# A change to a kernel

A Trainium2 kernel in raw Bass. Each change is traced through the code before it is run; then its result is given, and at the end why.

## The inputs

From the reference program:

~~~python
D_MODEL = 2048
BATCH = 1
SEQ = 256
DEPTH = 1
CHUNK = 64
N_META = 16
CONV_WIDTH = D_MODEL // 2
CONV_GROUPS = 8
CONV_KERNEL = 31
HEAD_DIM = 128
N_DELTA_HEADS = (D_MODEL // 2) // HEAD_DIM
DELTA_WIDTH = N_DELTA_HEADS * HEAD_DIM
SHORT_CONV = 4
MIX_WIDTH = CONV_WIDTH + DELTA_WIDTH
N_GROUPS = 4
EXPERTS_PER_GROUP = 8
N_EXPERTS = N_GROUPS * EXPERTS_PER_GROUP
TOP_K = 2
D_EXPERT = 512
EPS = 1e-6
IN_COLS = 2 * CONV_WIDTH + 4 * DELTA_WIDTH + 2 * N_DELTA_HEADS
kernel_name = 'hybrid_conformer_deltanet_hmoe'
_drawn_inputs = setup_inputs
def setup_inputs(seed: int = 0) -> dict:
    key = jax.random.key(seed)
    ks = jax.random.split(key, 24)
    f32 = jnp.float32
    def nrm(k, shape, scale):
        return jax.random.normal(k, shape, f32) * scale
    dt = jnp.exp(jax.random.uniform(ks[9], (DEPTH, N_DELTA_HEADS), f32, math.log(1e-3), math.log(1e-1)))
    return {
        'x': nrm(ks[0], (BATCH, SEQ, D_MODEL), 1.0),
        'meta': nrm(ks[1], (N_META, D_MODEL), 1.0),
        'attn_norm': 1.0 + nrm(ks[2], (DEPTH, D_MODEL), 0.02),
        'w_in': nrm(ks[3], (DEPTH, D_MODEL, IN_COLS), D_MODEL ** -0.5),
        'conv_dw_w': nrm(ks[4], (DEPTH, CONV_KERNEL, CONV_WIDTH), CONV_KERNEL ** -0.5),
        'conv_dw_b': nrm(ks[5], (DEPTH, CONV_WIDTH), 0.02),
        'conv_ln_g': 1.0 + nrm(ks[6], (DEPTH, CONV_WIDTH), 0.02),
        'conv_ln_b': nrm(ks[7], (DEPTH, CONV_WIDTH), 0.02),
        'short_conv_w': nrm(ks[8], (DEPTH, SHORT_CONV, 3 * DELTA_WIDTH), SHORT_CONV ** -0.5),
        'a_log': jnp.log(jax.random.uniform(ks[10], (DEPTH, N_DELTA_HEADS), f32, 1.0, 16.0)),
        'dt_bias': dt + jnp.log(-jnp.expm1(-dt)),
        'delta_norm_g': 1.0 + nrm(ks[11], (DEPTH, HEAD_DIM), 0.02),
        'w_out': nrm(ks[12], (DEPTH, MIX_WIDTH, D_MODEL), MIX_WIDTH ** -0.5),
        'ffn_norm': 1.0 + nrm(ks[13], (DEPTH, D_MODEL), 0.02),
        'w_group': nrm(ks[14], (DEPTH, D_MODEL, N_GROUPS), D_MODEL ** -0.5),
        'b_group': nrm(ks[15], (DEPTH, N_GROUPS), 0.01),
        'w_router': nrm(ks[16], (DEPTH, D_MODEL, N_EXPERTS), D_MODEL ** -0.5),
        'b_router': nrm(ks[17], (DEPTH, N_EXPERTS), 0.01),
        'w_gate': nrm(ks[18], (DEPTH, N_EXPERTS, D_MODEL, D_EXPERT), D_MODEL ** -0.5),
        'w_up': nrm(ks[19], (DEPTH, N_EXPERTS, D_MODEL, D_EXPERT), D_MODEL ** -0.5),
        'w_down': nrm(ks[20], (DEPTH, N_EXPERTS, D_EXPERT, D_MODEL), D_EXPERT ** -0.5),
        'final_norm': 1.0 + nrm(ks[21], (D_MODEL,), 0.02),
    }
def setup_inputs(seed=0):
    import zlib
    import numpy as np
    out = dict(_drawn_inputs(seed))
    spreads = {}
    factors = {'attn_norm': 3.403,
     'conv_ln_g': 12.531,
     'conv_ln_b': 24.536,
     'delta_norm_g': 3.714,
     'ffn_norm': 2.875,
     'b_group': 177.141,
     'b_router': 5.294,
     'final_norm': 21.144,
     'conv_dw_b': 3.368}
    for name, (base, spread) in spreads.items():
        noise = np.random.default_rng([zlib.crc32(name.encode()), seed]).standard_normal(out[name].shape)
        drawn = base * np.exp(spread * noise) if base else spread * noise
        out[name] = jnp.asarray(drawn.astype(out[name].dtype))
    for name, factor in factors.items():
        out[name] = (out[name] * factor).astype(out[name].dtype)
    return out
~~~

## The kernel

This version passes the check below. Parts that the changes do not touch are left out, as marked.

~~~python
from contextlib import ExitStack
import concourse.bass as bass
import numpy as np
from concourse import mybir
F32 = mybir.dt.float32
I32 = mybir.dt.int32
U32 = mybir.dt.uint32
ALU = mybir.AluOpType
ACT = mybir.ActivationFunctionType
AX = mybir.AxisListType.X
P = 128
D = 2048
KD = D // P
META = 16
SEQ = 256
TT = SEQ // P
T = META + SEQ
# ... lines 18 to 36 left out
HISTORY = TAPS - 1 - META
C_ID, C_UP, C_LOW, C_SUP, C_ONE, C_I64, C_I32 = 0, 128, 256, 384, 512, 640, 768
C_END = 800
LEVELS = [1, 2, 4, 8, 16, 32, 64]
CHUNKS = [(0, META), (META, P), (META + P, P)]
GROUPS = [(c, hh) for hh in range(2) for c in range(3)]
def shape_constants():
    i, j = np.arange(P)[:, None], np.arange(P)[None, :]
    cst = np.zeros((P, C_END), np.float32)
    cst[:, C_ID:C_ID + P] = i == j
    cst[:, C_UP:C_UP + P] = i <= j
    cst[:, C_LOW:C_LOW + P] = i > j
    cst[:, C_SUP:C_SUP + P] = i < j
    cst[:, C_ONE:C_ONE + P] = 1
    cst[:, C_I64:C_I64 + P] = j % CAP
    cst[:, C_I32:C_I32 + NE] = np.arange(NE)
    masks = np.zeros((P, len(LEVELS), P), np.float32)
    for n, b in enumerate(LEVELS):
        masks[:, n] = (i // (2 * b) == j // (2 * b)) & (i // b % 2 == 1) & (j // b % 2 == 0)
    return cst, masks.reshape(P, -1)
# ... lines 57 to 70 left out
def delta_counts(engine):
    at, n = {}, 0
    for g in GROUPS:
        for e in delta_events(engine, g[0]):
            n += 1
            at[(g, e)] = n
    return at
PE_AT, ACT_AT, DVE_AT, POOL_AT = (delta_counts(e) for e in ("pe", "act", "dve", "pool"))
FIRST_COLUMN = {"a": 0, "b": CW, "c": 2 * CW, "z": 2 * CW + QKV * P}
BLOCKS = [("b", 0), ("a", 0)] + [("c", o + 4 * hh) for hh in range(2) for o in (8, 16, 0)] + \
    [("b", 4), ("a", 4), ("z", 0), ("z", 4)]
def tile_order():
    tiles, b = [], 0
# ... lines 84 to 90 stand in the diff
            b += 1
    return tiles
TILES = tile_order()
LAST_C = [max(n for n, tl in enumerate(TILES) if tl[0] == "c" and tl[1] % 8 // 4 == hh) for hh in range(2)]
C_ORDER = [tl[1] for tl in TILES if tl[0] == "c"]
TILES_THROUGH = [1 + max(n for n, tl in enumerate(TILES) if tl[2] == b) for b in range(len(BLOCKS))]
# ... lines 97 to 103 stand in the diff
    q, half = 0, -1
    for c, hh in GROUPS:
        if hh != half:
            q, half = max(q, 4 * (LAST_C[hh] + 1) + 2), hh
        for event in delta_events("pe", c):
            if q < len(slots):
                slots[q] = True
            q += 1 + PAUSE_AFTER.get(event, 0)
    return [slots[i:i + 4] for i in range(0, len(slots), 4)]
# ... lines 113 to 118 stand in the diff
                  a_log, dt_bias, delta_norm_g, w_out, ffn_norm, w_group, b_group, w_router, b_router,
                  w_gate, w_up, w_down, final_norm, cst_in, masks_in, out):
    with ExitStack() as ctx:
        def sb(name, cols, dt=F32):
            return ctx.enter_context(nc.sbuf_tensor(name, [P, cols], dt))
        def sem(name):
            return ctx.enter_context(nc.semaphore(name))
        ring = sb("ring", SLOTS * SLOT)
        region_h = sb("region_h", 4096)
        region_u = sb("region_u", KD * T)
# ... lines 129 to 131 left out
        cst = sb("cst", C_END)
        masks = sb("masks", len(LEVELS) * P)
        cols = sb("cols", 57 + 96 + 248)
        rows = sb("rows", 4 * P)
        w_ba = sb("w_ba", KD * 16)
        w_rt = sb("w_rt", KD * 36)
        g_ffn_pm = sb("g_ffn_pm", KD)
# ... lines 139 to 141 left out
        small = sb("small", 416)
        rounds_i = sb("rounds_i", 2, I32)
        idx_u = sb("idx_u", 32, U32)
        banks = [ctx.enter_context(nc.psum_tensor(f"bank{i}", [P, BANK], F32))[:, :] for i in range(8)]
# ... lines 146 to 151 left out
        ident, upper, lower = cst[:, C_ID:C_ID + P], cst[:, C_UP:C_UP + P], cst[:, C_LOW:C_LOW + P]
        supper, ones = cst[:, C_SUP:C_SUP + P], cst[:, C_ONE:C_ONE + P]
        mask3 = masks[:, :].rearrange("p (l n) -> p l n", n=P)
        g_attn, g_ffn, g_delta = cols[:, 0:16], cols[:, 16:32], cols[:, 32:33]
        short_w = cols[:, 57:153].rearrange("p (j c) -> p j c", c=QKV)
        dw_w = cols[:, 153:401].rearrange("p (j c) -> p j c", c=8)
        x_in = region_q[:, 0:4096].rearrange("p (t n) -> p t n", t=TT)
        m_in = region_m[0:META, 0:D]
        junk = region_u[:, 0:D]
        uT = region_u[:, 0:KD * T].rearrange("p (k t) -> p k t", t=T)
# ... lines 162 to 164 left out
        def temp(n, base=region_h):
# ... lines 166 to 171 left out
        h_res = region_h[:, :].rearrange("p (t n) -> p t n", t=TT)
        un = region_u[:, 0:4096].rearrange("p (t n) -> p t n", t=TT)
# ... lines 174 to 177 left out
        lgT = rows[0:36, 0:SEQ]
# ... lines 179 to 184 left out
        sel_g = region_m[:, 0:256].rearrange("p (t n) -> p t n", t=TT)
        sel_w = region_m[:, 256:512].rearrange("p (t n) -> p t n", t=TT)
        sel_wT = region_m[:, 512:768]
        fin_rows = rows[0:KD, 2 * P:3 * P]
        junk2 = region_m[:, 768:2816]
        ssq = small[:, 0:3]
        rstd = small[:, 3:6]
        ba_tok = small[:, 8:56].rearrange("p (c n) -> p c n", c=3)
        beta = small[:, 56:80].rearrange("p (c n) -> p c n", c=3)
        gdec = small[:, 80:104].rearrange("p (c n) -> p c n", c=3)
        ta = small[:, 104:128].rearrange("p (c n) -> p c n", c=3)
        tb = small[:, 128:152].rearrange("p (c n) -> p c n", c=3)
        ea = small[:, 152:160]
        egs = small[:, 160:232].rearrange("p (c n) -> p c n", c=3)
        kk, rk, qq, rq = (small[:, 232 + 4 * i:236 + 4 * i] for i in range(4))
# ... lines 200 to 206 stand in the diff
        gi = small[:, 104:120].rearrange("p (t n) -> p t n", t=TT)
        goh = small[:, 120:128].rearrange("p (t n) -> p t n", t=TT)
        gneg = small[:, 128:136].rearrange("p (t n) -> p t n", t=TT)
        gex = small[:, 136:144].rearrange("p (t n) -> p t n", t=TT)
        pg = small[:, 144:146]
        ngm = small[:, 146:148]
        es = small[:, 148:212].rearrange("p (t n) -> p t n", t=TT)
        ev = small[:, 212:228].rearrange("p (t n) -> p t n", t=TT)
        ei = small[:, 228:244].rearrange("p (t n) -> p t n", t=TT)
        dv = small[:, 244:246]
        ex = small[:, 246:248]
        w1 = small[:, 248:250]
        w2 = small[:, 250:252]
        oh1 = small[:, 252:316].rearrange("p (t n) -> p t n", t=TT)
        oh2 = small[:, 316:380].rearrange("p (t n) -> p t n", t=TT)
        cmx = small[:, 380:381]
        rnd = small[:, 381:384]
        ssh = small[:, 384:386]
        rsh = small[:, 386:388]
        idx3 = idx_u[:, :].rearrange("p (a t n) -> p a t n", a=2, t=TT)
        rank3 = masks[:, 0:TT * NE].rearrange("p (t n) -> p t n", t=TT)
        comb3 = masks[:, TT * NE:2 * TT * NE].rearrange("p (t n) -> p t n", t=TT)
        slot_full = [sem(f"slot_full{s}") for s in range(SLOTS)]
        slot_free = [sem(f"slot_free{s}") for s in range(SLOTS)]
# ... lines 231 to 237 stand in the diff
        out_stored = sem("out_stored")
        zeroed = sem("zeroed")
        rstd_ready = sem("rstd_ready")
        extra_full = [sem(f"extra_full{i}") for i in range(4)]
        a_full = [sem(f"a_full{i}") for i in range(2)]
# ... lines 243 to 247 left out
        x_normed = sem("x_normed")
        x_squared = sem("x_squared")
        warm_zeroed = sem("warm_zeroed")
        x_turned = sem("x_turned")
        ut_dve = sem("ut_dve")
        ut_act = sem("ut_act")
        cols_turned = sem("cols_turned")
        cols_ready = sem("cols_ready")
# ... lines 256 to 263 left out
        tile_read0 = sem("tile_read0")
        tile_read1 = sem("tile_read1")
# ... lines 266 to 312 left out
        class Order:
            def __init__(self, eng, s):
                self.eng, self.s, self.n, self.base = eng, s, 0, 0
            def then(self, ins):
                ins.then_inc(self.s, 1)
                self.n += 1
                return ins
            def settle(self):
                self.eng.wait_ge(self.s, self.base + self.n)
        def b4(ap, n=P):
            return ap.unsqueeze(2).to_broadcast([ap.shape[0], 4, n])
        def m4(ap):
            return ap.unsqueeze(1).to_broadcast([ap.shape[0], 4, ap.shape[1]])
        bk = [b_[:, :].rearrange("p (h n) -> p h n", h=4) for b_ in banks]
        lnh = small[:, 388:389]
        ssp = small[:, 392:396]
        ssq4 = small[:, 396:400]
# ... lines 330 to 336 left out
        out_v = out[0].rearrange("(t p) n -> p t n", p=P)
        def read_rounds(eng):
            eng.wait_ge(plan_ready, 1)
            return eng.value_load(rounds_i[0:1, 0:1], min_val=1, max_val=SEQ // CAP)
        @block.sync
# ... lines 342 to 352 stand in the diff
                     (w_rt3[:, :, 0:NG], w_group[0].rearrange("(k p) n -> p k n", p=P)),
                     (w_rt3[:, :, NG:], w_router[0].rearrange("(k p) n -> p k n", p=P)),
# ... lines 355 to 365 stand in the diff
                    if b >= 3 and g < 3:
                        sp.wait_ge(slot_free[s], b // 3)
                    elif b >= 3:
                        sp.wait_ge(tile_done, TILES_THROUGH[b - 3])
                    c0 = FIRST_COLUMN[BLOCKS[b][0]] + P * BLOCKS[b][1]
                    sp.dma_start(slot[s].rearrange("p (k n) -> p k n", k=4),
                                 w_in_v[:, 4 * g:4 * g + 4, c0:c0 + 512]).then_inc(slot_full[s], 16)
            for n, k in enumerate(K_ORDER):
                if n >= SLOTS:
                    if n == KD - 1:
                        sp.wait_ge(conv_tap, 8 * TAPS)
                    else:
                        sp.wait_ge(delta_pe, PE_AT[(GROUPS[-1], "back")])
                    sp.dma_start(w_slots[n], w_out_v[k]).then_inc(extra_full[n - SLOTS], 16)
                    continue
                if n % 4 < 3:
                    sp.wait_ge(slot_free[n], len(BLOCKS) // 3)
                else:
                    sp.wait_ge(tile_done, TILES_THROUGH[len(BLOCKS) - 3 + n // 4])
                sp.dma_start(w_slots[n], w_out_v[k]).then_inc(slot_full[n], 16)
            sp.wait_ge(delta_dve, DVE_AT[(GROUPS[-1], "back")])
            sp.dma_start(h_res, x_v).then_inc(h_loaded, 16)
            def expert_of(view, e, ahead, half):
                return view[ahead + e, half] if isinstance(e, int) else view[ahead:NE, half][e]
            def load_a(e, ahead, u, x_):
                if isinstance(u, int) and u + ahead < 2:
                    for s in (0, 1, 2, 3):
                        sp.wait_ge(slot_free[8 * x_ + s], FREED[8 * x_ + s])
                else:
                    sp.wait_ge(a_free, u + ahead - 1)
                sp.dma_start(half_a[x_][0], expert_of(gate_v, e, ahead, 0)).then_inc(a_full[x_], 16)
                sp.dma_start(half_a[x_][1], expert_of(up_v, e, ahead, 0)).then_inc(a_full[x_], 16)
            def load_b(e, ahead, u):
                if isinstance(u, int) and u + ahead == 0:
                    for s in (4, 5, 6, 7):
                        sp.wait_ge(slot_free[s], FREED[s])
                else:
                    sp.wait_ge(gu_done, u + ahead)
                sp.dma_start(half_b[0], expert_of(gate_v, e, ahead, 1)).then_inc(b_full, 16)
                sp.dma_start(half_b[1], expert_of(up_v, e, ahead, 1)).then_inc(b_full, 16)
            def load_d(e, ahead, u):
                if isinstance(u, int) and u + ahead == 0:
                    sp.wait_ge(out_done, 4 * TT)
                else:
                    sp.wait_ge(down_done, u + ahead)
                for i in (1, 0):
                    sp.dma_start(down_w[i], expert_of(down_v, e, ahead, i)).then_inc(d_full[i], 16)
# ... lines 413 to 432 left out
            with sp.Fori(2, NE - 3, 2) as e:
                stream(e, e)
            last_pair_of(NE - 2)
            rounds = read_rounds(sp)
            with sp.If(rounds > 1):
                with sp.Fori(1, rounds) as r:
# ... lines 439 to 441 left out
                    with sp.Fori(0, NE - 3, 2) as e:
                        stream(e, r * NE + e)
                    last_pair_of(r * NE + NE - 2)
            for i in range(2 * TT):
                sp.wait_ge(fin_dve, i + 1)
                v = slice(D // 2 * (i % 2), D // 2 * (i % 2 + 1))
                sp.dma_start(out_v[:, i // 2, v], un[:, i // 2, v]).then_inc(out_stored, 16)
            sp.wait_ge(out_stored, 16 * 2 * TT)
        @block.tensor
        def _(pe):
            mm, tr = nc.tensor.matmul, nc.tensor.transpose
# ... lines 453 to 476 stand in the diff
                    last = mm(banks[4][0:16, 0:T], w_ba[:, 16 * k:16 * (k + 1)], uT[:, k, :], start=k == 0, stop=k == KD - 1)
                last.then_inc(ba_done, 1)
            def gate_turns():
                pe.wait_ge(ba_copied, 1)
                for c, (t0, m) in enumerate(CHUNKS):
                    last = tr(banks[5][0:m, 16 * c:16 * (c + 1)], baT[:, t0:t0 + m], ident[0:16, 0:16])
                last.then_inc(ba_turned, 1)
            def decay_sums():
                pe.wait_ge(gate_dve, 6)
                for c, (t0, m) in enumerate(CHUNKS):
                    o = 24 * c
                    mm(banks[6][0:m, o:o + 8], upper[0:m, 0:m], gdec[0:m, c, :], start=True, stop=True)
                    mm(banks[6][0:m, o + 8:o + 16], lower[0:m, 0:m], gdec[0:m, c, :], start=True, stop=True)
                    last = mm(banks[6][:, o + 16:o + 24], ones[0:m, :], gdec[0:m, c, :], start=True, stop=True)
                last.then_inc(gsum_done, 1)
            def project(n, b, j, width):
                if n >= 2:
# ... lines 494 to 499 stand in the diff
                                  uT[:, 4 * g + k, T - width:T], start=g == k == 0, stop=g == k == 3)
                    if g == 3:
                        last.then_inc(tile_done, 1)
                    elif j == 3:
                        last.then_inc(slot_free[s], 1)
                    yield
            def delta():
                pe.wait_ge(gexp_ready, 9)
                prev = None
                for g in GROUPS:
# ... lines 510 to 517 left out
                    for j, h in heads:
                        tr(bk[2][0:m, j, :], k_(h), ident)
                        tr(bk[3][0:m, j, :], v_(h), ident)
                        if c:
                            tr(bk[4][0:m, j, :], q_(h), ident)
                        last = mm(bk[5][0:m, j, 0:m], k_(h), k_(h), start=True, stop=True)
# ... lines 524 to 527 left out
                    for j, h in heads:
                        last = mm(bk[6][0:m, j, 0:m], ug[0:m, j, 0:m], lower[0:m, 0:m], start=True, stop=True)
                    if c:
                        mm(banks[7][0:m, :], lower[0:m, 0:m], ug[0:m, :, 0:m], start=True, stop=True)
                        for j, h in heads:
                            last = mm(bk[2][0:m, j, 0:m], k_(h), q_(h), start=True, stop=True)
# ... lines 534 to 536 left out
                    for j, h in heads:
                        last = tr(bk[3][0:m, j, 0:m], lmask[0][0:m, j, 0:m], ident[0:m, 0:m])
                    if c:
                        pe.wait_ge(delta_dve, DVE_AT[(g, "att")])
                        for j, h in heads:
                            mm(bk[5][:, j, :], k_(h), state[:, h, :], start=True, stop=True)
                            last = mm(bk[2][:, j, :], q_(h), state[:, h, :], start=True, stop=True)
                    last.then_inc(delta_pe, 1)
                    yield
                    for v in range(1, n_levels(c)):
                        pe.wait_ge(delta_pool, POOL_AT[(g, f"mask{v}")])
                        pe.wait_ge(delta_dve, DVE_AT[(g, "lvl0" if v == 1 else f"b{v - 1}")])
                        for j, h in heads:
                            last = mm(bk[3][0:m, j, 0:m], lmask[v % 2][0:m, j, 0:m], y_inv[0:m, j, 0:m],
# ... lines 551 to 554 left out
                        for j, h in heads:
                            last = mm(bk[4][0:m, j, 0:m], x_inv[0:m, j, 0:m], scratch[0:m, j, 0:m], start=True, stop=True)
                            if v < n_levels(c) - 1:
                                last = mm(bk[6][0:m, j, 0:m], scratch[0:m, j, 0:m], x_inv[0:m, j, 0:m],
# ... lines 559 to 562 left out
                    for j, h in heads:
                        last = mm(bk[7][0:m, j, :], y_inv[0:m, j, 0:m], r_tok[0:m, j, :], start=True, stop=True)
# ... lines 565 to 568 left out
                    for j, h in heads:
                        if c < 2:
                            last = mm(bk[6][:, j, :], k_tok[0:m, j, :], w_tok[0:m, j, :], start=True, stop=True)
                        if c:
                            last = mm(bk[4][:, j, :], att[0:m, j, 0:m], w_tok[0:m, j, :], start=True, stop=True)
                    last.then_inc(delta_pe, 1)
                    yield
                    if c:
                        pe.wait_ge(delta_dve, DVE_AT[(g, "scale")])
                        for j, h in heads:
                            last = tr(bk[3][:, j, :], o_tok[:, j, :], ident)
                        last.then_inc(delta_pe, 1)
                        yield
                    prev = g
            steps = delta()
            for n, (kind, _, b, j) in enumerate(TILES):
# ... lines 585 to 590 stand in the diff
                    gate_turns()
                if n == 14:
                    decay_sums()
            for _ in steps:
                pass
            def project_out(t, chunks, quarters=range(4)):
                for n_k in chunks:
# ... lines 598 to 604 left out
                    for q in quarters:
                        last = mm(banks[4 * t + q], mixT[:, k, P * t:P * (t + 1)], w_slots[n_k][:, BANK * q:BANK * (q + 1)],
                                  start=n_k == 0, stop=n_k == KD - 1)
                        if n_k == KD - 1:
# ... lines 609 to 612 left out
            def router(t):
                for g in range(4):
# ... lines 615 to 618 left out
                    for k in range(4):
                        last = tr(banks[g % 2][:, P * k:P * (k + 1)], h_res[:, t, P * (4 * g + k):P * (4 * g + k + 1)], ident)
# ... lines 621 to 625 left out
                    for k in range(4):
                        kk_ = 4 * g + k
                        last = mm(banks[2][0:36, P * t:P * (t + 1)], w_rt[:, 36 * kk_:36 * (kk_ + 1)], uTf[g % 2][:, k, :],
                                  start=kk_ == 0, stop=kk_ == KD - 1)
                    last.then_inc(logit_part, 1)
                    yield
                mm(banks[2][0:36, 400:401], ident[:, 0:36], ident[:, 0:1], start=True, stop=True).then_inc(logits_done, 1)
                pe.wait_ge(logits_copied, t + 1)
                tr(banks[3][:, 36 * t:36 * (t + 1)], lgT[:, P * t:P * (t + 1)], ident[0:36, 0:36]).then_inc(logits_turned, 1)
                yield
            for q, tile_read in enumerate((tile_read0, tile_read1)):
# ... lines 637 to 642 left out
            for i in range(4):
                pe.wait_ge(conv_tap, 2 * TAPS * (i + 1))
                mm(banks[4 + i], ones, mixT[:, 2 * i:2 * i + 2, :], start=True, stop=True).then_inc(ln_pe, 1)
            for _ in project_out(0, range(4, SQUARES_AFTER)):
                pass
            for i in range(4):
                pe.wait_ge(ln_act, i + 1)
                mm(banks[4 + i], ones, ln_sq[i], start=True, stop=True).then_inc(ln_pe, 1)
# ... lines 651 to 667 left out
            pe.wait_ge(route_dve, TT)
# ... lines 669 to 673 left out
            mm(ranks[:, 2 * NE:], ones, oh1[:, 1, :], start=False, stop=True).then_inc(ranks_done, 1)
# ... lines 675 to 735 left out
            def scatter(p):
# ... lines 737 to 739 left out
                for i in range(8):
                    if i >= 2:
                        pe.wait_ge(scatter_read, 8 * p + i - 1)
                    mm(banks[7 if i % 2 else 2], sel_wT[:, P * (i // 4):P * (i // 4 + 1)],
# ... lines 744 to 758 left out
            def one_round(r):
                first = isinstance(r, int)
                gather(r * PAIRS)
                if first:
# ... lines 763 to 775 left out
            for k in range(KD):
                c0 = P * (k % 4)
                last = mm(banks[(0, 1, 5, 6)[k // 4]][:, c0:c0 + P], ident[0:KD, k:k + 1].to_broadcast([KD, P]), fin_rows,
# ... lines 779 to 781 left out
        def _(act):
            act_fn = nc.scalar.activation
            own = Order(act, order_act)
            def ln_exp_table():
                act.preload_act_table_set("natural_log_exp_and_others")
            ln_exp_table()
            def rstd_of(i, m):
                own.then(act_fn(lnt[0:m, i:i + 1], ssq[0:m, i:i + 1], ACT.Ln, bias=EPS, scale=1.0 / D))
# ... lines 790 to 819 stand in the diff
                act.wait_ge(tile_done, n + 1)
                if i == 0:
                    act.wait_ge(zeroed, 3)
                act_fn(raw[:, C_ORDER[i], SHORT - 1:], banks[n % 2][:, 0:T], ACT.Copy).then_inc(
                    (tile_read0, tile_read1)[n % 2], 1)
# ... lines 825 to 828 left out
            def gate_logits():
# ... lines 830 to 832 left out
                act.wait_ge(later_loaded, 16 * N_LATER)
# ... lines 834 to 836 left out
            def decays():
                act.wait_ge(gsum_done, 1)
                for c, (_, m) in enumerate(CHUNKS):
                    for at, n_ in ((0, m), (8, m), (16, P)):
                        act_fn(egs[0:n_, c, at:at + 8], banks[6][0:n_, 24 * c + at:24 * c + at + 8], ACT.Exp
                               ).then_inc(gexp_ready, 1)
            def delta():
                for g in GROUPS:
# ... lines 845 to 847 left out
                    act_fn(k_tok[0:m], bk[2][0:m], ACT.Copy)
                    act_fn(r_tok[0:m], bk[3][0:m], ACT.Copy)
                    last = act_fn(scratch[0:m], bk[2][0:m], ACT.Square)
                    if c:
                        last = act_fn(x_inv[0:m], bk[4][0:m], ACT.Square)
# ... lines 853 to 855 left out
                    own.then(act_fn(lnt[0:m], kk[0:m], ACT.Ln, bias=EPS))
                    if c:
                        own.then(act_fn(lnq[0:m], qq[0:m], ACT.Ln, bias=EPS))
                    own.settle()
                    own.then(act_fn(rk[0:m], lnt[0:m], ACT.Exp, scale=-0.5))
                    if c:
                        own.then(act_fn(rq[0:m], lnq[0:m], ACT.Exp, scale=-0.5))
                        own.then(act_fn(rq2[0:m], lnq[0:m], ACT.Exp, scale=-1.0))
# ... lines 864 to 869 left out
                    for v in range(1, n_levels(c)):
                        act.wait_ge(delta_pe, PE_AT[(g, f"a{v}")])
                        act_fn(scratch[0:m, :, 0:m], bk[3][0:m, :, 0:m], ACT.Copy).then_inc(delta_act, 1)
# ... lines 873 to 875 left out
                    act_fn(w_tok[0:m], bk[7][0:m], ACT.Copy).then_inc(delta_act, 1)
# ... lines 877 to 893 left out
            for n, (kind, j, _, _) in enumerate(TILES):
# ... lines 895 to 908 left out
                elif kind == "b":
                    gate(n, kind, m_gate).then_inc((tile_read0, tile_read1)[n % 2], 1)
# ... lines 911 to 917 left out
            for i in range(4):
                act.wait_ge(ln_dve, i + 1)
                act_fn(ln_sq[i], mixT[:, 2 * i:2 * i + 2, :], ACT.Square).then_inc(ln_act, 1)
# ... lines 921 to 930 left out
            for t in range(TT):
# ... lines 932 to 942 left out
                act_fn(lgT[:, P * t:P * (t + 1)], banks[2][0:36, P * t:P * (t + 1)], ACT.Copy).then_inc(logits_copied, 1)
# ... lines 944 to 957 left out
            def take_weights(p):
                act.wait_ge(selw_turned, p + 1)
                act_fn(sel_wT, banks[7][:, 0:SEQ], ACT.Copy).then_inc(selw_ready, 1)
            def take_y(u, x_):
                act.wait_ge(down_done, u + 1)
                for v in range(2):
                    c0 = 1024 * v + BANK
                    last = act_fn(ypair[CAP * x_:CAP * (x_ + 1), c0:c0 + BANK], banks[4][CAP * v:CAP * (v + 1), :], ACT.Copy)
# ... lines 966 to 992 left out
            for t in range(TT):
                for q in range(4):
                    act.wait_ge(scatter_read, first_added + 4 * t + q)
                    v = slice(BANK * q, BANK * (q + 1))
                    own.then(act_fn(junk2[:, v], h_res[:, t, v], ACT.Square, accum_out=ssp[:, q:q + 1]))
                own.settle()
                own.then(act_fn(ssq4, ssp, ACT.Copy, accum_out=ssh[:, t:t + 1]))
                own.settle()
                own.then(act_fn(lnh, ssh[:, t:t + 1], ACT.Ln, bias=EPS, scale=1.0 / D))
                own.settle()
                act_fn(rsh[:, t:t + 1], lnh, ACT.Exp, scale=-0.5).then_inc(fin_act, 1)
        @block.vector
        def _(dve):
            tt, ts, stt = dve.tensor_tensor, dve.tensor_scalar, dve.scalar_tensor_tensor
            own = Order(dve, order_dve)
# ... lines 1008 to 1034 stand in the diff
                dve.wait_ge(later_loaded, 16 * N_LATER)
                dve.tensor_copy(ba_tok[0:META, 0, :], banks[5][0:META, 0:16])
                step(dve.tensor_copy(ba_tok[:, 1:3, :], banks[5][:, 16:48].rearrange("p (c n) -> p c n", c=2)))
                dtb3 = dt_b[:, :].unsqueeze(1).to_broadcast([P, 3, NH])
                tt(tb[:, :, :], ba_tok[:, :, NH:], dtb3, ALU.add).then_inc(gate_dve, 1)
                dve.wait_ge(gate_dve, 1)
                stt(out=ta[:, :, :], in0=tb[:, :, :], scalar=-1.0, in1=tb[:, :, :], op0=ALU.mult, op1=ALU.max)
                ts(gdec[:, :, :], tb[:, :, :], 0.0, None, ALU.max).then_inc(gate_dve, 1)
                dve.wait_ge(gate_act, 4)
                tt(gdec[:, :, :], gdec[:, :, :], ta[:, :, :], ALU.add).then_inc(gate_dve, 1)
                dve.wait_ge(gate_dve, 3)
                stt(out=gdec[:, :, :], in0=gdec[:, :, :], scalar=-1.0, in1=ea.unsqueeze(1).to_broadcast([P, 3, NH]),
                    op0=ALU.mult, op1=ALU.mult).then_inc(gate_dve, 1)
                ts(beta[:, :, :], beta[:, :, :], 1.0, None, ALU.add).then_inc(gate_dve, 1)
                dve.wait_ge(gate_dve, 5)
                dve.reciprocal(beta[:, :, :], beta[:, :, :]).then_inc(gate_dve, 1)
            def short_conv(n, i):
                ch = C_ORDER[i]
                acc = conv_acc[:, T * (i % 2):T * (i % 2 + 1)]
                dve.wait_ge((tile_read0, tile_read1)[n % 2], n // 2 + 1)
                if i >= 2:
                    dve.wait_ge(silu_done, i - 1)
                step(ts(acc, raw[:, ch, 0:T], short_w[:, 0, ch:ch + 1], None, ALU.mult))
                for j in range(1, SHORT):
                    ins = stt(out=acc, in0=raw[:, ch, j:j + T], scalar=short_w[:, j, ch:ch + 1], in1=acc,
# ... lines 1060 to 1064 left out
            def delta():
                dve.wait_ge(gexp_ready, 9)
                for g in GROUPS:
# ... lines 1068 to 1072 left out
                    tt(ug[0:m, :, 0:m], m4(upper[0:m, 0:m]), b4(gdec[0:m, c, hs4], m), ALU.mult)
# ... lines 1074 to 1080 left out
                    own.then(tt(decay[0:m, :, 0:m], decay[0:m, :, 0:m], bk[5][0:m, :, 0:m], ALU.mult))
                    own.then(tt(coef_b[0:m], beta[0:m, c, hs4], rk[0:m], ALU.mult))
                    if c:
                        tt(coef_a[0:m], e_up, rk[0:m], ALU.mult)
                    own.settle()
                    step(tt(coef_s[0:m], coef_b[0:m], rk[0:m], ALU.mult))
                    tt(decay[0:m, :, 0:m], decay[0:m, :, 0:m], b4(coef_s[0:m], m), ALU.mult).then_inc(delta_dve, 1)
                    if c:
                        dve.wait_ge(delta_act, ACT_AT[(g, "att")])
                        tt(att[0:m, :, 0:m], att[0:m, :, 0:m], bk[2][0:m, :, 0:m], ALU.mult).then_inc(delta_dve, 1)
# ... lines 1091 to 1099 left out
                    tt(r_tok[0:m], r_tok[0:m], b4(coef_b[0:m]), ALU.mult).then_inc(delta_dve, 1)
# ... lines 1101 to 1111 left out
                    if c:
# ... lines 1113 to 1118 left out
                        else:
                            dve.wait_ge(delta_pool, POOL_AT[(g, "fade")])
                            tt(state[:, hs4], state[:, hs4], bk[6], ALU.add).then_inc(delta_dve, 1)
                        dve.wait_ge(delta_act, ACT_AT[(g, "norm")])
                        step(stt(out=coef_o, in0=ro, scalar=HD ** -0.5, in1=rq, op0=ALU.mult, op1=ALU.mult))
                        tt(o_tok, o_tok, b4(coef_o), ALU.mult).then_inc(delta_dve, 1)
# ... lines 1125 to 1127 left out
                        z4 = mixT[:, 8 + 4 * hh:12 + 4 * hh, t0 - META:t0 - META + P]
                        if n_z:
                            last = stt(out=z4[:, 0:n_z], in0=bk[3][:, 0:n_z], scalar=g_delta, in1=z4[:, 0:n_z],
                                       op0=ALU.mult, op1=ALU.mult)
                        if n_z < 4:
                            last = ts(z4[:, n_z:], bk[3][:, n_z:], g_delta, None, ALU.mult)
# ... lines 1134 to 1139 left out
            def conv():
                for j0 in range(0, 8, 2):
                    for tap in range(TAPS):
                        for j in (j0, j0 + 1):
# ... lines 1144 to 1147 left out
                            stt(out=acc, in0=glu[:, j, tap:tap + SEQ], scalar=dw_w[:, tap, j:j + 1],
                                in1=acc if tap else cols[:, 33 + j:34 + j].to_broadcast([P, SEQ]),
# ... lines 1150 to 1160 left out
                    count -= 1
            def gate(n, kind, j, m):
                nonlocal n_gated, n_silu_z
                width = SEQ if kind == "z" else T
                e = gate_e[:, T * (m % 2):T * (m % 2) + width]
# ... lines 1166 to 1172 stand in the diff
                if kind == "a":
                    step(tt(glu[:, j, HISTORY:], banks[n % 2][:, 0:T], e, ALU.mult))
                    n_gated = j + 1
                else:
                    step(tt(e, banks[n % 2][:, 0:SEQ], e, ALU.mult))
                    for c in (1, 2):
                        v, ec = mixT[:, 8 + j, P * (c - 1):P * c], e[:, P * (c - 1):P * c]
                        g = (c, j // 4)
                        if g in back_done:
                            dve.wait_ge(delta_dve, DVE_AT[(g, "back")])
                            own.then(tt(v, v, ec, ALU.mult))
                        else:
                            own.then(dve.tensor_copy(v, ec))
                    own.settle()
                    n_silu_z += 1
                dve.sem_inc((tile_read0, tile_read1)[n % 2], 1)
                dve.sem_inc(gated, 1)
# ... lines 1190 to 1195 stand in the diff
                            next(steps, None)
                        some_taps(TAPS_BETWEEN)
                else:
                    some_taps(TAPS_BEFORE)
                if kind == "c":
# ... lines 1201 to 1213 left out
            for i in range(4):
                pr = mixT[:, 2 * i:2 * i + 2, :]
                dve.wait_ge(ln_pe, i + 1)
                stt(out=pr, in0=banks[4 + i][:, :].rearrange("p (c n) -> p c n", c=2), scalar=-1.0 / P, in1=pr,
                    op0=ALU.mult, op1=ALU.add).then_inc(ln_dve, 1)
            for i in range(4):
                pr = mixT[:, 2 * i:2 * i + 2, :]
                dve.wait_ge(ln_act, 5 + i)
                step(tt(pr, pr, ln_sq[i], ALU.mult))
                for j in (2 * i, 2 * i + 1):
                    last = ts(mixT[:, j, :], mixT[:, j, :], cols[:, 41 + j:42 + j], cols[:, 49 + j:50 + j], ALU.mult, ALU.add)
                last.then_inc(ln_dve, 1)
            i4 = cst[:, C_I32:C_I32 + NG]
            i32 = cst[:, C_I32:C_I32 + NE]
            def route(t):
                dve.wait_ge(logits_turned, t + 1)
                own.then(dve.memset(g8[:, t, NG:], -NEG))
                step(stt(out=logit[:, t, :], in0=banks[3][:, 36 * t:36 * (t + 1)], scalar=rsh[:, t:t + 1], in1=bias36[:, :],
# ... lines 1232 to 1234 left out
                ts(ngm[:, t:t + 1], gm8[:, t, 0:1], -1.0, None, ALU.mult).then_inc(route_first, 1)
                step(dve.max_index(out=idx3[:, 0, t, :], in_max=gm8[:, t, :], in_values=g8[:, t, :]))
                step(dve.tensor_copy(gi[:, t, :], idx3[:, 0, t, :]))
                step(ts(goh[:, t, :], i4, gi[:, t, 0:1], None, ALU.is_equal))
                e_g = es[:, t, :].rearrange("p (g n) -> p g n", g=NG)
                l_g = logit[:, t, NG:].rearrange("p (g n) -> p g n", g=NG)
                own.then(ts(gneg[:, t, :], goh[:, t, :], NEG, -NEG, ALU.mult, ALU.add))
                step(tt(e_g, l_g, goh[:, t, :].unsqueeze(2).to_broadcast([P, NG, EPG]), ALU.mult))
                step(tt(e_g, e_g, gneg[:, t, :].unsqueeze(2).to_broadcast([P, NG, EPG]), ALU.add))
                step(dve.max(out=ev[:, t, :], in_=es[:, t, :]))
                tt(dv[:, t:t + 1], ev[:, t, 1:2], ev[:, t, 0:1], ALU.subtract).then_inc(route_second, 1)
# ... lines 1246 to 1250 left out
                tt(oh1[:, t, :], oh1[:, t, :], rank3[:, t, 0:NE], ALU.add).then_inc(route_dve, 1)
# ... lines 1252 to 1262 left out
            for t in range(TT):
                lag = (4, 1)[t]
                for i_q in range(4 + lag):
                    if i_q < 4:
                        dve.wait_ge(out_done, 4 * t + i_q + 1)
                        v = h_res[:, t, BANK * i_q:BANK * (i_q + 1)]
                        tt(v, v, banks[4 * t + i_q][:, :], ALU.add).then_inc(h_ready, 1)
                    if i_q >= lag:
# ... lines 1271 to 1275 left out
                        tt(uTf[g % 2], bk[g % 2], b4(g_ffn[:, 4 * g:4 * g + 4]), ALU.mult).then_inc(utf_ready, 1)
# ... lines 1277 to 1281 left out
            dve.wait_ge(route_dve, TT)
# ... lines 1283 to 1310 left out
            def gated_hidden(u, x_):
# ... lines 1312 to 1314 left out
                tt(hid[CAP:P, :], hs[CAP:P, :], banks[x_][CAP:P, :], ALU.mult).then_inc(hid_ready, 1)
# ... lines 1316 to 1321 left out
            def add_scattered(p):
                for i in range(8):
                    dve.wait_ge(scatter_done, 8 * p + i + 1)
                    v = h_res[:, i // 4, BANK * (i % 4):BANK * (i % 4 + 1)]
                    tt(v, v, banks[7 if i % 2 else 2][:, :], ALU.add).then_inc(scatter_read, 1)
# ... lines 1327 to 1369 left out
        def _(pool):
            pool.memset(region_h[:, 0:P + BANK], 0.0).then_inc(warm_zeroed, 1)
            pool.memset(glu[:, :, 0:HISTORY], 0.0).then_inc(zeroed, 1)
            pool.memset(ba_tok[:, :, :], 0.0).then_inc(zeroed, 1)
            pool.wait_ge(x_turned, 2 * 4 + 1)
# ... lines 1375 to 1401 left out
            pool.wait_ge(later_loaded, 16 * N_LATER)
# ... lines 1403 to 1408 left out
def kernel(**inputs):
# ... lines 1410 to 1417 left out
    for name, a in named:
        arrays[f"in_{name}_dram"] = a
        args.append(nc.dram_tensor(f"in_{name}_dram", a.shape, _mybir.dt.from_np(a.dtype), kind="ExternalInput").ap())
    args.append(nc.dram_tensor("out_0_dram", (1, SEQ, D), F32, kind="ExternalOutput").ap())
# ... lines 1422 to 1424 left out
~~~

## The check

Each version is built for the chip and then run in the instruction-level simulator with its race detector on. The run must end, and the outputs must be finite and agree with the reference within bounds. A version can fail by a data race, a semaphore race, a deadlock, NaN or inf, wrong values, a read of memory that it has not written, or a refusal by the build. The simulator fills memory that was never written with NaN and refuses most reads of bytes that still belong to an earlier tile.

## Change 1, to the kernel above

~~~diff
--- before.py
+++ after.py
@@ -84,7 +84,7 @@
     while b < len(BLOCKS):
         kind, first = BLOCKS[b]
         if kind == "b":
-            tiles += [(k, first + j, b + i, j) for j in range(4) for i, k in enumerate("ba")]
+            tiles += [(k, first + j, b + i, j) for two in ((0, 1), (2, 3)) for i, k in enumerate("ba") for j in two]
             b += 2
         else:
             tiles += [(kind, first + j, b, j) for j in range(4)]
@@ -97,7 +97,7 @@
 K_ORDER = list(range(8, 16)) + list(range(8))
 FREED = [1 if s % 4 == 3 else len(BLOCKS) // 3 + 1 for s in range(SLOTS)]
 SLOT_USES = len(BLOCKS) // 3 + 1
-N_PARAMS, N_LATER = 10, 9
+N_FIRST, N_ROWS, N_LATER = 7, 3, 10
 PAUSE_AFTER = {"turn": 1, "apply": 1}
 def step_slots():
     slots = [False] * (4 * len(TILES))
@@ -113,6 +113,7 @@
 STEP_SLOTS = step_slots()
 SQUARES_AFTER = 7
 WARM = 6
+UT_BY_DVE, UT_BY_ACT = (0, 1, 2, 4, 6), (3, 5, 7)
 TAPS_BEFORE = 11
 TAPS_BETWEEN = 2
 def hybrid_kernel(nc, x, meta, attn_norm, w_in, conv_dw_w, conv_dw_b, conv_ln_g, conv_ln_b, short_conv_w,
@@ -200,7 +201,6 @@
         coef_s, coef_a, coef_b, coef_o = (small[:, 248 + 4 * i:252 + 4 * i] for i in range(4))
         oo, ro, rq2, lnt = (small[:, 264 + 4 * i:268 + 4 * i] for i in range(4))
         lnq = small[:, 280:284]
-        diag = small[0:META, 400:416]
         logit = small[:, 0:72].rearrange("p (t n) -> p t n", t=TT)
         g8 = small[:, 72:88].rearrange("p (t n) -> p t n", t=TT)
         gm8 = small[:, 88:104].rearrange("p (t n) -> p t n", t=TT)
@@ -231,7 +231,8 @@
         x_loaded0 = sem("x_loaded0")
         x_loaded1 = sem("x_loaded1")
         meta_loaded = sem("meta_loaded")
-        params_loaded = sem("params_loaded")
+        first_loaded = sem("first_loaded")
+        rows_loaded = sem("rows_loaded")
         later_loaded = sem("later_loaded")
         h_loaded = sem("h_loaded")
         fin_loaded = sem("fin_loaded")
@@ -342,11 +343,11 @@
         def _(sp):
             sp.dma_start(x_in[:, 0, :], x_v[:, 0, :]).then_inc(x_loaded0, 16)
             sp.dma_start(x_in[:, 1, :], x_v[:, 1, :]).then_inc(x_loaded1, 16)
-            sp.dma_start(m_in, meta).then_inc(meta_loaded, 16)
             w_rt3 = w_rt[:, :].rearrange("p (k n) -> p k n", k=KD)
             c_ba = FIRST_COLUMN["z"] + NH * P
             later = [(w_ba[:, :].rearrange("p (k n) -> p k n", k=KD),
                       w_in[0, :, c_ba:c_ba + 2 * NH].rearrange("(k p) n -> p k n", p=P)),
+                     (cst[:, C_UP:], cst_in[:, C_UP:]),
                      (dt_b[:, :], dt_bias[0, :].partition_broadcast(P)),
                      (alog_b[:, :], a_log[0, :].partition_broadcast(P)),
                      (masks[:, :], masks_in),
@@ -355,11 +356,17 @@
                      (bias36[:, 0:NG], b_group[0, :].partition_broadcast(P)),
                      (bias36[:, NG:], b_router[0, :].partition_broadcast(P)),
                      (g_ffn_pm[:, :], ffn_norm[0].rearrange("(p k) -> p k", k=KD))]
+            dw = conv_dw_w[0].rearrange("j (c n) -> (j c) n", n=P)
             for b in range(len(BLOCKS)):
+                if b == 2:
+                    sp.dma_start(rows[0:96, P:2 * P], short_conv_w[0].rearrange("j (c n) -> (j c) n", n=P)
+                                 ).then_inc(rows_loaded, 16)
+                    for i in range(2):
+                        sp.dma_start(rows[0:124, P * (2 + i):P * (3 + i)], dw[124 * i:124 * (i + 1), :]).then_inc(rows_loaded, 16)
                 if b == 3:
                     for dst, src in later:
                         sp.dma_start(dst, src).then_inc(later_loaded, 16)
-                    sp.wait_ge(cols_turned, 1)
+                    sp.wait_ge(cols_turned, 2)
                     sp.dma_start(fin_rows, final_norm.rearrange("(r n) -> r n", n=P)).then_inc(fin_loaded, 16)
                 for g in range(4):
                     s = 4 * (b % 3) + g
@@ -453,24 +460,25 @@
             pe.wait_ge(warm_zeroed, 1)
             for _ in range(WARM):
                 mm(banks[7], region_h[:, 0:P], region_h[:, P:P + BANK], start=True, stop=True)
-            pe.wait_ge(params_loaded, 16 * N_PARAMS)
-            for i, (n, at) in enumerate(((57, 0), (96, 57), (124, 153), (124, 277))):
-                last = tr(banks[7][:, at:at + n], rows[0:n, P * i:P * (i + 1)], ident[0:n, 0:n])
-            last.then_inc(cols_turned, 1)
+            pe.wait_ge(first_loaded, 16 * N_FIRST)
+            tr(banks[7][:, 0:57], rows[0:57, 0:P], ident[0:57, 0:57]).then_inc(cols_turned, 1)
+            pe.wait_ge(x_normed, 1)
+            for k in range(KD):
+                last = tr(banks[6][:, META * k:META * (k + 1)], m_in[:, P * k:P * (k + 1)], ident[0:META, 0:META])
+            last.then_inc(x_turned, 1)
             for i in range(2 * 4):
                 t, g = i // 4, i % 4
-                pe.wait_ge(x_normed, t + 1)
-                if i >= 6:
-                    pe.wait_ge((ut_dve, ut_act)[i % 2], (i - 6) // 2 + 1)
+                pe.wait_ge(x_normed, 2 + 2 * t + g // 2)
+                if i >= 5:
+                    pe.wait_ge(ut_dve, 2 + UT_BY_DVE.index(i - 5))
                 for k in range(4):
-                    last = tr(bk[i % 6][:, k, :], x_in[:, t, P * (4 * g + k):P * (4 * g + k + 1)], ident)
+                    last = tr(bk[1 + i % 5][:, k, :], x_in[:, t, P * (4 * g + k):P * (4 * g + k + 1)], ident)
                 last.then_inc(x_turned, 1)
-            pe.wait_ge(x_normed, 3)
-            for k in range(KD):
-                last = mm(banks[6][:, META * k:META * (k + 1)], m_in[:, P * k:P * (k + 1)], diag, start=True, stop=True)
-            last.then_inc(x_turned, 1)
-            pe.wait_ge(ut_act, 4)
-            pe.wait_ge(ut_dve, 5)
+            def turn_rows():
+                pe.wait_ge(rows_loaded, 16 * N_ROWS)
+                for i, (n, at) in enumerate(((96, 57), (124, 153), (124, 277))):
+                    last = tr(banks[7][:, at:at + n], rows[0:n, P * (i + 1):P * (i + 2)], ident[0:n, 0:n])
+                last.then_inc(cols_turned, 1)
             def gate_products():
                 pe.wait_ge(later_loaded, 16 * N_LATER)
                 for k in range(KD):
@@ -494,6 +502,12 @@
                     pe.wait_ge((tile_read0, tile_read1)[n % 2], n // 2)
                 for g in range(4):
                     s = 4 * (b % 3) + g
+                    if n == 0:
+                        for i in (g, 4 + g):
+                            if i in UT_BY_DVE:
+                                pe.wait_ge(ut_dve, 2 + UT_BY_DVE.index(i))
+                            else:
+                                pe.wait_ge(ut_act, 1 + UT_BY_ACT.index(i))
                     pe.wait_ge(slot_full[s], 16 * (b // 3 + 1))
                     for k in range(4):
                         last = mm(banks[n % 2][:, 0:width], slot[s][:, 512 * k + P * j:512 * k + P * (j + 1)],
@@ -585,6 +599,8 @@
                 for quarter, _ in enumerate(project(n, b, j, SEQ if kind == "z" else T)):
                     if STEP_SLOTS[n][quarter]:
                         next(steps, None)
+                if n == 2:
+                    turn_rows()
                 if n == 10:
                     gate_products()
                 if n == 11:
@@ -790,30 +806,27 @@
                 own.settle()
                 act_fn(rstd[0:m, i:i + 1], lnt[0:m, i:i + 1], ACT.Exp, scale=-0.5).then_inc(rstd_ready, 1)
             rows_of = ((attn_norm, 0), (ffn_norm, 16), (delta_norm_g, 32), (conv_dw_b, 33), (conv_ln_g, 41), (conv_ln_b, 49))
-            loads = [(cst[:, :], cst_in)]
-            loads += [(rows[r:r + a.shape[1] // P, 0:P], a[0].rearrange("(r n) -> r n", n=P)) for a, r in rows_of]
-            loads.append((rows[0:96, P:2 * P], short_conv_w[0].rearrange("j (c n) -> (j c) n", n=P)))
-            dw = conv_dw_w[0].rearrange("j (c n) -> (j c) n", n=P)
-            loads += [(rows[0:124, P * (2 + i):P * (3 + i)], dw[124 * i:124 * (i + 1), :]) for i in range(2)]
-            assert len(loads) == N_PARAMS
-            for dst, src in loads:
-                act.dma_start(dst, src).then_inc(params_loaded, 16)
+            loads = [(m_in, meta, meta_loaded), (ident, cst_in[:, 0:P], first_loaded)]
+            loads += [(rows[r:r + a.shape[1] // P, 0:P], a[0].rearrange("(r n) -> r n", n=P), first_loaded) for a, r in rows_of]
+            assert len(loads) == 1 + N_FIRST
+            for dst, src, loaded in loads:
+                act.dma_start(dst, src).then_inc(loaded, 16)
+            act.wait_ge(x_squared, 1)
+            rstd_of(0, META)
             act.wait_ge(x_loaded0, 16)
             own.then(act_fn(junk, x_in[:, 0, :], ACT.Square, accum_out=ssq[:, 1:2]))
             own.settle()
             rstd_of(1, P)
-            act.wait_ge(x_squared, 1)
+            act.wait_ge(x_loaded1, 16)
+            own.then(act_fn(region_h[:, D:], x_in[:, 1, :], ACT.Square, accum_out=ssq[:, 2:3]))
+            own.settle()
             rstd_of(2, P)
-            act.wait_ge(meta_loaded, 16)
-            own.then(act_fn(junk[0:META], m_in, ACT.Square, accum_out=ssq[0:META, 0:1]))
-            own.settle()
-            rstd_of(0, META)
             act.wait_ge(cols_ready, 1)
-            for i in range(1, 2 * 4, 2):
+            for i in UT_BY_ACT:
                 t, g = i // 4, i % 4
-                act.wait_ge(x_turned, i + 1)
+                act.wait_ge(x_turned, 2 + i)
                 for k in range(4):
-                    last = act_fn(uT[:, 4 * g + k, META + P * t:META + P * (t + 1)], bk[i % 6][:, k, :], ACT.Copy,
+                    last = act_fn(uT[:, 4 * g + k, META + P * t:META + P * (t + 1)], bk[1 + i % 5][:, k, :], ACT.Copy,
                                   scale=g_attn[:, 4 * g + k:4 * g + k + 1])
                 last.then_inc(ut_act, 1)
             def take_raw(n, i):
@@ -1008,27 +1021,38 @@
             def step(ins):
                 own.then(ins)
                 own.settle()
-            dve.wait_ge(x_loaded1, 16)
-            stt(out=region_h[:, 2048:4096], in0=x_in[:, 1, :], scalar=1.0, in1=x_in[:, 1, :], op0=ALU.mult, op1=ALU.mult,
-                accum_out=ssq[:, 2:3]).then_inc(x_squared, 1)
-            for t in range(TT):
-                dve.wait_ge(rstd_ready, t + 1)
-                ts(x_in[:, t, :], x_in[:, t, :], rstd[:, t + 1:t + 2], None, ALU.mult).then_inc(x_normed, 1)
+            dve.wait_ge(meta_loaded, 16)
+            stt(out=region_h[0:META, D:], in0=m_in, scalar=1.0, in1=m_in, op0=ALU.mult, op1=ALU.mult,
+                accum_out=ssq[0:META, 0:1]).then_inc(x_squared, 1)
             dve.wait_ge(cols_turned, 1)
-            dve.tensor_copy(cols[:, 0:57], banks[7][:, 0:57])
-            dve.tensor_copy(cols[:, 57:153], banks[7][:, 57:153])
-            dve.tensor_copy(cols[:, 153:401], banks[7][:, 153:401]).then_inc(cols_ready, 1)
-            dve.wait_ge(rstd_ready, 3)
-            ts(diag, ident[0:META, 0:META], rstd[0:META, 0:1], None, ALU.mult).then_inc(x_normed, 1)
+            dve.tensor_copy(cols[:, 0:57], banks[7][:, 0:57]).then_inc(cols_ready, 1)
+            dve.wait_ge(rstd_ready, 1)
+            ts(m_in, m_in, rstd[0:META, 0:1], None, ALU.mult).then_inc(x_normed, 1)
+            def normalise(t):
+                dve.wait_ge(rstd_ready, 2 + t)
+                for half in range(2):
+                    v = x_in[:, t, D // 2 * half:D // 2 * (half + 1)]
+                    ts(v, v, rstd[:, t + 1:t + 2], None, ALU.mult).then_inc(x_normed, 1)
+            def take_x(i):
+                t, g = i // 4, i % 4
+                dve.wait_ge(x_turned, 2 + i)
+                tt(uT[:, 4 * g:4 * g + 4, META + P * t:META + P * (t + 1)], bk[1 + i % 5], b4(g_attn[:, 4 * g:4 * g + 4]), ALU.mult
+                   ).then_inc(ut_dve, 1)
+            normalise(0)
             dve.wait_ge(cols_ready, 1)
-            for i in range(0, 2 * 4, 2):
-                t, g = i // 4, i % 4
-                dve.wait_ge(x_turned, i + 1)
-                tt(uT[:, 4 * g:4 * g + 4, META + P * t:META + P * (t + 1)], bk[i % 6], b4(g_attn[:, 4 * g:4 * g + 4]), ALU.mult
-                   ).then_inc(ut_dve, 1)
-            dve.wait_ge(x_turned, 2 * 4 + 1)
+            dve.wait_ge(x_turned, 1)
             tt(uT[:, :, 0:META], banks[6][:, 0:KD * META].rearrange("p (k n) -> p k n", n=META),
                g_attn.unsqueeze(2).to_broadcast([P, KD, META]), ALU.mult).then_inc(ut_dve, 1)
+            take_x(0)
+            take_x(1)
+            normalise(1)
+            for i in UT_BY_DVE[2:]:
+                take_x(i)
+            def take_rows():
+                dve.wait_ge(cols_turned, 2)
+                dve.tensor_copy(cols[:, 57:153], banks[7][:, 57:153])
+                dve.tensor_copy(cols[:, 153:401], banks[7][:, 153:401]).then_inc(cols_ready, 1)
+                dve.wait_ge(cols_ready, 2)
             def gates():
                 dve.wait_ge(ba_turned, 1)
                 dve.wait_ge(zeroed, 3)
@@ -1166,7 +1190,7 @@
                 if kind == "z":
                     dve.wait_ge(gate_exp, j + 1)
                 else:
-                    dve.wait_ge((tile_read0, tile_read1)[(n - 1) % 2], (n - 1) // 2 + 1)
+                    dve.wait_ge((tile_read0, tile_read1)[n % 2], n // 2)
                     dve.wait_ge(tile_done, n + 1)
                 step(ts(e, e, 1.0, None, ALU.add))
                 step(dve.reciprocal(e, e))
@@ -1190,6 +1214,8 @@
             steps = delta()
             i_c = m_gate = 0
             for n, (kind, j, _, _) in enumerate(TILES):
+                if n == 3:
+                    take_rows()
                 if n > LAST_C[0]:
                     for due in STEP_SLOTS[n]:
                         if due:
~~~

### Trace

1. Hunks in order.
 - Tile order: a b/a pair becomes b,b,a,a.
 - Constants: `N_FIRST, N_ROWS, N_LATER = 7, 3, 10`, `UT_BY_DVE`, `UT_BY_ACT`.
 - `diag` goes. `params_loaded` splits into `first_loaded` and `rows_loaded`.
 - SP: meta load leaves, `cst[:, C_UP:]` joins `later`, three `rows` loads enter at b == 2, and `cols_turned` is awaited at 2.
 - PE: meta transposes come first on bank 6, x uses banks 1 to 5, `turn_rows` follows tile 2, and the `uT` waits move into tile 0.
 - ACT: fewer loads, all three rstd in the order meta, x0, x1, and blocks 3, 5, 7.
 - DVE: meta square, in-place meta scaling, half-row normalising, `take_x`, `take_rows`, and a new gate wait.

2. Load counts. `loads` holds m_in on `meta_loaded`, then ident plus six `rows_of` entries on `first_loaded`: 7, and the assert 1 + 7 = 8 matches. `later` held w_ba, dt_b, alog_b, masks, two w_rt, two bias36 and g_ffn_pm, nine in all; with cst it is 10. The row loads are one short-conv and two dw, so 3. Every wait uses the full multiple of 16, so no partial count from mixed DMAs can pass.

3. Is any part of `cst[:, C_UP:]` read before it lands? PE's first printed use is `decay_sums` after n == 14, behind `gate_products` at n == 10 with `later_loaded, 16 * N_LATER`. DVE waits on it in `gates`, and its `delta` starts with `gexp_ready` 9, which follows `decay_sums`. Pool has the same wait; its lines 1375 to 1401 are left out. Early PE transposes need only `ident`, behind `first_loaded`.

4. Start-up chain. DVE squares m_in into `region_h[0:META, D:]`, giving x_squared 1. ACT does rstd 0 (rstd_ready 1), then x0 (2), then x1 (3). PE turns `rows[0:57]` to bank 7, giving cols_turned 1; DVE copies (cols_ready 1), waits rstd_ready 1 and scales m_in, giving x_normed 1. PE then transposes 16 slices of [16,128] with a 16x16 identity into bank 6 columns 0 to 255: x_turned 1. The old product with diag(rstd) gave the same numbers.

5. Scratch aliasing. ACT's x1 square writes `region_h[:, D:]`, overlapping DVE's meta junk; `act.wait_ge(x_squared, 1)` orders that. PE's warm matmuls read columns 0 to 639 only. `junk` is `region_u[:, 0:D]`, which overlaps uT. DVE's first uT write is the meta part, after `normalise(0)` has waited for rstd_ready 2, raised after ACT settled the x0 square. That orders the pair. DVE never waits x_loaded1 now, but rstd_ready 3 follows ACT's `x_loaded1` wait, and also ACT's read of x1 before `normalise(1)` overwrites it.

6. x blocks. x_normed runs 1 (meta), 2, 3 (t=0 halves), 4, 5. PE waits `2 + 2 * t + g // 2`: i=0 and 1 want 2, i=2 and 3 want 3, i=4 wants 4, i=7 wants 5. Half 0 is columns 0 to 1023, which is exactly g 0 and 1. Bank `1 + i % 5`: i=0..4 take banks 1..5, then i=5,6,7 take 1,2,3. Bank reuse waits are ut_dve 2, 3, 4. DVE's increments are meta 1, block 0 at 2, block 1 at 3, block 2 at 4, block 4 at 5, block 6 at 6. Each reuse wait therefore names the proper reader.

7. Can this part lock? `take_x(0)` and `take_x(1)` need x_turned 2 and 3, which need x_normed 2 only. `normalise(1)` then releases i=4. i=5 needs ut_dve 2, already given. ACT waits x_turned 5, 7, 9 for blocks 3, 5, 7, and PE gives 9 in all. Pool's unchanged `2 * 4 + 1` equals 9 and now means the last x block, so all x_in reads are behind it. No circle forms.

8. Tile 0 replaces the two removed waits. g=0 waits ut_dve 2 and 5; g=1 waits ut_dve 3 and ut_act 2; g=2 waits ut_dve 4 and 6; g=3 waits ut_act 1 and 3. ut_dve 2 includes the meta columns, since DVE wrote them earlier and its queue is strict FIFO by the Trainium skill's TensorE page. Tile 0 writes bank 0, unused so far. Tile 1 writes bank 1, whose last reader is ACT on block 5, awaited at g=1. Banks 4, 5 and 6 are reused only from n == 10 on.

9. Tile order: 0 b0, 1 b1, 2 a0, 3 a1, 4 b2, 5 b3, 6 a2, 7 a3. The sigmoid of a's partner sits at n-2, same parity, count (n-2)//2+1 = n//2: n=2 waits tile_read0 1, n=6 waits 3, n=34 waits 17. tile_read0 now mixes ACT (0), DVE (2), ACT (4), DVE (6). Could DVE's come before ACT's? DVE waits ACT's first, and PE's tile 4 waits `n // 2` = 2 before ACT can see it. Each threshold has one set of increments.

10. gate_e has two halves. b0 and b1 fill 0 and 1, a0 and a1 consume 0 and 1, and b2 needs a0 gated. The ACT gate's own wait is left out; z tiles already use two halves ahead of DVE. Blocks 0 and 1 now end at n=5 and n=7; `TILES_THROUGH` is computed by max and gives 6 and 8, and `slot_free` still fires at j == 3. LAST_C and C_ORDER do not move.

11. Row parameters. PE's `turn_rows` after tile 2 needs rows_loaded 48; SP issues those at b == 2 with no wait before. Tile 2 needs only ACT's b0. SP's wait for cols_turned 2 holds back block 3 and beyond, which PE reaches at n=12. `fin_rows` overwrites `rows[0:KD, 2P:3P]` after that transpose. Bank 7 columns 0 to 56 were read by DVE before ut_dve 2, so PE's write does not meet that read.

12. Is `dw_w` read before `take_rows`? n_gated becomes 1 inside n=2, after that tile's taps, and `take_rows` heads n=3 with a wait on cols_ready 2. The third copy carries the increment; the unmarked second copy precedes it in DVE's FIFO queue. The generator's check of n_gated is in left-out lines. `short_w` is first used at n=8. ACT needs only `g_attn`, in the first 57 columns.

13. Weighing. No printed count, bank or alias fails. The riskiest new access is tile 1's write to bank 1 after ACT's read of block 5, closed by the tile-0 wait `1 + UT_BY_ACT.index(i)` = 2. Remaining doubt lies in left-out users of `cols` or the ACT gate wait. The version is expected to pass.

Verdict before the run: it passes the check (chance of passing: 85 in 100).

### Result

The version passed the check. It also gave the right result on a Trainium2 chip.

## Why change 1 passed

A near version failed with a data race:

~~~text
PsumBankConflict: PSUM bank conflict (core 0): DVE READ(bank0) and the earlier PE WRITE(bank0) both use PSUM bank 0, partitions 0-31, and nothing orders them: the earlier instruction is PE instruction #59 and engine DVE is only synchronized with PE instructions through #51.
Prior Instruction I-480 :  PE Matmult out=[dt.float32@bank0_set:[[512, 128], [1, 272]]] in=[dt.float32@region_u_set+816:[[4352, 128], [1, 272]], dt.float32@ring_set+1536:[[24576, 128], [1, 128]]] start_tensor_calc=False stop_tensor_calc=False tile_size=(128, 128) tile_position=(0, 0) 
[cut]
~~~

From that version to this one:

~~~diff
--- before.py
+++ after.py
@@ -470,8 +470,8 @@
                 t, g = i // 4, i % 4
                 pe.wait_ge(x_normed, 2 + 2 * t + g // 2)
-                if i >= 6:
-                    pe.wait_ge(ut_dve, 2 + UT_BY_DVE.index(i - 6))
+                if i >= 5:
+                    pe.wait_ge(ut_dve, 2 + UT_BY_DVE.index(i - 5))
                 for k in range(4):
-                    last = tr(bk[i % 6][:, k, :], x_in[:, t, P * (4 * g + k):P * (4 * g + k + 1)], ident)
+                    last = tr(bk[1 + i % 5][:, k, :], x_in[:, t, P * (4 * g + k):P * (4 * g + k + 1)], ident)
                 last.then_inc(x_turned, 1)
             def turn_rows():
@@ -827,5 +827,5 @@
                 act.wait_ge(x_turned, 2 + i)
                 for k in range(4):
-                    last = act_fn(uT[:, 4 * g + k, META + P * t:META + P * (t + 1)], bk[i % 6][:, k, :], ACT.Copy,
+                    last = act_fn(uT[:, 4 * g + k, META + P * t:META + P * (t + 1)], bk[1 + i % 5][:, k, :], ACT.Copy,
                                   scale=g_attn[:, 4 * g + k:4 * g + k + 1])
                 last.then_inc(ut_act, 1)
@@ -1037,5 +1037,5 @@
                 t, g = i // 4, i % 4
                 dve.wait_ge(x_turned, 2 + i)
-                tt(uT[:, 4 * g:4 * g + 4, META + P * t:META + P * (t + 1)], bk[i % 6], b4(g_attn[:, 4 * g:4 * g + 4]), ALU.mult
+                tt(uT[:, 4 * g:4 * g + 4, META + P * t:META + P * (t + 1)], bk[1 + i % 5], b4(g_attn[:, 4 * g:4 * g + 4]), ALU.mult
                    ).then_inc(ut_dve, 1)
             normalise(0)
~~~

The tightest place is tile 0's first matmuls. The change replaces the full `ut_act`/`ut_dve` waits with waits per quarter, so at g=0 PE waits only for blocks 0 and 4: `ut_dve` 2 and 5. Block 6 (`ut_dve` 6) is awaited only at g=2. What keeps this right is `bk[1 + i % 5]`: the x blocks use banks 1 to 5, so bank 0 has no reader when tile 0 writes it.

The near version used `bk[i % 6]`, which puts block 6 in bank 0. Its message shows a PE matmul into bank 0 with moving operand `region_u_set+816`, which is 3 × 272, and `ring_set+1536`, which is 3 × 512. That is g=0, k=3, j=0 of tile 0. The message does not name the DVE read of bank 0, but its numbers fix it as `take_x(6)`. PE issues 6 warm matmuls, 1 parameter transpose, 16 meta transposes and 32 x transposes, so #59 is the fourth matmul of tile 0, and #51 is the last transpose of block 6, the one `take_x(6)` waits for. Block 0, the other bank-0 block, is covered by `ut_dve` 2.

The rule is in the message (one bank, partitions 0-31, nothing orders them) and in the Trainium skill's PSUM page, which has engines kept apart by bank and quadrant.

Tile 1's bank 1 held blocks 0 and 5. Tile 0's waits at g=0 (`ut_dve` 2) and g=1 (`ut_act` 2) cover both readers.

The trace in hindsight. The forecast was right. Step 8 decided it: it lists the per-quarter waits (2 and 5; 3 and `ut_act` 2; 4 and 6; `ut_act` 1 and 3) and states that tile 0 "writes bank 0, unused so far". That is the fact the near version lacks. Step 6 supplies it with banks 1 to 5. Step 13 picks tile 1's bank 1 as the riskiest access; that wait is real, but the near version broke one tile earlier, on bank 0. Step 10's claim on the ACT gate wait and step 12's on the `n_gated` check rest on left-out lines; the pass shows neither caused a failure in this run.

To carry over. When a full wait before a PSUM bank's reuse is split into waits per piece, list which bank each staged block sits in and check that every reader of the bank is awaited before the first write to it, not merely before the operands that reader produces are needed.
